# A change to a kernel

A Trainium2 kernel in raw Bass. Each change is traced through the code before it is run; then its result is given, and at the end why.

## The inputs

From the reference program:

~~~python
D_MODEL = 1024
BATCH = 1
SEQ = 512
DEPTH = 2
CHUNK = 64
N_MIXERS = 2
N_MLSTM = (DEPTH + 1) // 2
N_DIFF = DEPTH // 2
M_HEADS = 4
M_DK = D_MODEL // M_HEADS
M_DV = D_MODEL // M_HEADS
M_CONV = 4
M_IN_COLS = 2 * M_HEADS * M_DK + 2 * M_HEADS * M_DV + 2 * M_HEADS
D_HEADS = 8
D_HD = D_MODEL // (2 * D_HEADS)
D_VD = 2 * D_HD
D_IN_COLS = 3 * D_HEADS * D_VD
Q_BLOCK = 128
REL_BUCKETS = 32
REL_MAX_DIST = 128
D_FF = 2816
FFN_CONV = 3
LN_EPS = 1e-5
DEEPNORM_ALPHA = (2.0 * DEPTH) ** 0.25
DEEPNORM_BETA = (8.0 * DEPTH) ** -0.25
N_A = DEPTH // 2
N_B = DEPTH - N_A
N_VRES = max(N_A - 1, 0)
HEAD_DIM = 64
N_HEADS = D_MODEL // HEAD_DIM
D_FF_2 = 4 * D_MODEL
DECAY_LORA = 64
AAA_LORA = 64
MV_LORA = 32
GATE_LORA = 160
N_MOD = 6
NORM_EPS = 1e-6
GN_EPS = 64e-5
L2_EPS = 1e-12
_drawn_inputs = setup_inputs
def setup_inputs(seed=0):
    out = dict(first_inputs(seed))
    for name, value in second_inputs(seed + 1).items():
        if name != "x":
            out[name + "_2"] = value
    return out
def setup_inputs(seed=0):
    import zlib
    import numpy as np
    out = dict(_drawn_inputs(seed))
    spreads = {}
    factors = {'m_conv_b': 5.471,
     'm_norm_g': 8.0,
     'd_norm_g': 8.0,
     'f_conv_b': 4.06,
     'rw_w1_2': 8.0,
     'rw_w2_2': 8.0,
     'rw_kk_2': 4.665,
     'rw_ka_2': 4.245,
     'rw_lnw_2': 5.213,
     'rw_lnb_2': 8.0,
     'kv_norm_g_2': 8.0,
     'kv_mod_b_2': 8.0,
     'kv_kg_2': 8.0,
     'fx_qg_2': 8.0,
     'final_g_2': 2.73}
    for name, (base, spread) in spreads.items():
        noise = np.random.default_rng([zlib.crc32(name.encode()), seed]).standard_normal(out[name].shape)
        drawn = base * np.exp(spread * noise) if base else spread * noise
        out[name] = __import__('jax').numpy.asarray(drawn.astype(out[name].dtype))
    for name, factor in factors.items():
        out[name] = (out[name] * factor).astype(out[name].dtype)
    return out
~~~

## The kernel

This version passes the check below. Parts that the changes do not touch are left out, as marked.

~~~python
import math
from contextlib import ExitStack
import numpy as np
import concourse.bass as bass
from concourse import mybir
from concourse.alu_op_type import AluOpType as ALU
F32 = mybir.dt.float32
F32R = mybir.dt.float32r
ACT = mybir.ActivationFunctionType
AX = mybir.AxisListType.X
P = 128
D = 1024
S = 512
KT = D // P
TT = S // P
# ... lines 16 to 21 left out
DFF = 2816
# ... lines 23 to 25 left out
A_HEADS, A_VD = 8, 128
LAM_INIT = 0.8 - 0.6 * math.exp(-0.3 * 1)
HD = 64
CH = 64
# ... lines 30 to 33 left out
def shape_constants():
    i = np.arange(P)
    row, col = i[:, None], i[None, :]
    same = row // CH == col // CH
    ident = (row == col)
    flip = (row + col == P - 1)
    upto = (row <= col) & same
    causal_q = np.where(col > row, NEG, 0.0)
    causal_k = np.where(row > col, NEG, 0.0)
    before = (row < col) & same
    core = [ident, flip, causal_q, causal_k]
    up = []
    for lv in range(6):
# ... lines 47 to 55 stand in the diff
    bucket = sum((n >= s).astype(np.int64) for s in starts) + 16 * (dist > 0)
    onehot = (np.arange(32)[:, None] == bucket[None, :])
    cat = lambda xs: np.concatenate([x.astype(np.float32) for x in xs], axis=1)
    return cat(core), cat(wkv), onehot.astype(np.float32)
IN_NAMES = [
# ... lines 61 to 75 left out
class Signal:
    def __init__(self, nc, name):
        self.sem, self.name, self.n, self.named = nc.alloc_semaphore(name), name, 0, {}
    def up(self, *key):
        self.n += 1
        if key:
            self.mark(*key)
        return self.sem, 1
    def landed(self, *key):
# ... lines 85 to 92 left out
    def then_inc(self, sem, by):
        return self
QUIET = Quiet()
class Queue:
    def __init__(self, e, live):
        self.e, self.live, self.level = e, live, {}
    def wait_ge(self, signal, *key):
        if not self.live:
            return
        value = signal.named[key] if key else signal.n
        if value > self.level.get(signal.name, 0):
            self.level[signal.name] = value
            self.e.wait_ge(signal.sem, value)
    def matmul(self, out, l, r, start, stop):
        if not self.live:
            return QUIET
        return self.e.matmul(out, l, r, start=start, stop=stop, skip_group_check=True)
    def transpose(self, out, in_, ident):
        return self.e.transpose(out, in_, ident) if self.live else QUIET
    def activation(self, out, in_, f, **kw):
        return self.e.activation(out, in_, f, **kw) if self.live else QUIET
    def tensor_tensor(self, out, a, b, op):
        return self.e.tensor_tensor(out, a, b, op) if self.live else QUIET
# ... lines 116 to 141 left out
class Arena:
    def __init__(self, nc, base, end):
        self.nc, self.top, self.end = nc, base, end
    def take(self, name, shape, dtype=F32):
        at = -(-self.top // 64) * 64
        size = 4
        for n in shape[1:]:
            size *= n
        self.top = at + size
        assert self.top <= self.end, (name, self.top - self.end)
        return self.nc.alloc_sbuf_tensor_at(name, shape, dtype, offset=at)
class Linear:
    def __init__(self, name, kind, w, turns, at, kts=KT, r0=0, ada=None):
        self.name, self.kind, self.w, self.turns, self.at = name, kind, w, turns, at
# ... lines 156 to 168 left out
class Net:
    def __init__(self, nc, ctx, args, out, scratch):
        self.nc, self.a, self.out, self.scratch = nc, args, out, scratch
        self.T, self.V = Signal(nc, "tensor_done"), Signal(nc, "vector_done")
        self.A, self.G = Signal(nc, "scalar_done"), Signal(nc, "pool_done")
# ... lines 174 to 188 left out
        self.bank = [ctx.enter_context(nc.psum_tensor(f"bank{i}", [P, 512], F32)) for i in range(8)]
        self.layout()
        self.linears()
    def layout(self):
        ar = self.ar = Arena(self.nc, -(-self.nc.sbuf_base // 64) * 64, self.nc.sbuf_usable_end)
        take = ar.take
        self.ident_t = take("core_constants", [P, 4 * P])
        self.ident = self.ident_t[:, 0:P]
# ... lines 197 to 202 left out
        self.cols, at = {}, 0
# ... lines 204 to 209 left out
        self.X = take("x_natural", [P, TT, D])
# ... lines 211 to 239 left out
        for layer in range(2):
# ... lines 241 to 244 left out
            self.f.append(f)
# ... lines 246 to 252 left out
        self.d_vals, self.d_lam = take("d_vals", [A_HEADS, ROWS]), take("d_lam", [P, 4 * HD])
# ... lines 254 to 258 left out
        self.d_gain = take("d_gain", [P, KT])
# ... lines 260 to 262 left out
        self.r_tw, self.r_ta, self.r_sg = take("r_tw", [65, S]), take("r_ta", [65, S]), take("r_sg", [P, 2, S])
        mix = ar.top
        self.r_u = take("r_u", [P, KT, S])
        ar.top = base
        self.r_xj = take("r_xj", [P, KT, S])
# ... lines 268 to 281 stand in the diff
            self.w_tiles += [high_tiles[:, j, :] for j in range(28 - low_part)]
        ar.top = mix
        self.r_g2a, self.r_g2b, self.r_gb = take("r_g2a", [P, D]), take("r_g2b", [32, D]), take("r_gate_rows", [P, D])
        self.g = []
        for layer in range(2):
# ... lines 287 to 292 left out
            self.g.append({"gb": gb, "xn": xn, "hid": hid, "relu": take(f"g{layer}_relu", [P, 4, S])})
# ... lines 294 to 296 left out
        self.x_gain, self.x_f2 = take("x_gain", [P, 2, HD]), take("x_cum_parts", [P, S])
# ... lines 298 to 310 left out
        take = self.ar.take
# ... lines 312 to 314 left out
        take = self.ar.take
        return (take(f"{s}_gate_rows", [P, D]), [take(f"{s}_ln_g", [P, D]), take(f"{s}_ln_b", [P, D])],
                take(f"{s}_lnst", [P, TT, 16]))
    def linears(self):
# ... lines 319 to 325 left out
        def blocks(which, b0, n):
# ... lines 327 to 334 left out
        halves = lambda off: lambda i, q: (i + off) * 256 + q * DFF
# ... lines 336 to 341 left out
        up, down = a["f_w_up"], a["f_w_down"]
# ... lines 343 to 367 left out
        at = 0
# ... lines 369 to 374 left out
    def row(self, name):
# ... lines 376 to 400 left out
    def sync_program(self, sp):
        a = self.a
        sp.dma_start(self.ident_t[:], a["core_constants"]).then_inc(*self.core_in.landed("core"))
        at = 0
# ... lines 405 to 441 left out
        tiles = list(L.tiles())
        per = len(L.pieces)
# ... lines 444 to 451 left out
    def sp_ada(self, sp, b):
# ... lines 453 to 459 left out
        sp.dma_start(self.arow[0:1, :], bias.unsqueeze(0)).then_inc(*self.ada_row_in.landed(b))
    def act_split(self, a, w):
# ... lines 462 to 466 left out
        a.activation(hi, raw, ACT.Copy).then_inc(*self.A.up("w high", w))
# ... lines 468 to 548 left out
        self.free[7] = (self.A, "mod", b)
    def act_ada(self, a, b):
        at = self.ada_blocks[b][2]
        a.wait_ge(self.T, "ada", b)
        a.activation(self.mod[:, at:at + 4], self.bank[7][:, 0:4], ACT.Copy).then_inc(*self.A.up("mod", b))
# ... lines 554 to 603 left out
    def pe_turn(self, pe, st, src, ready=None):
        for f in range(KT):
# ... lines 606 to 610 left out
            m.then_inc(*self.T.up("turned", st, f))
            self.free[b] = (self.A, "full", st, f)
    def act_turn(self, a, st, scale, bias):
        for f in range(KT):
# ... lines 615 to 617 left out
            a.wait_ge(self.T, "turned", st, f)
# ... lines 619 to 621 left out
            if f % 2:
                a.wait_ge(self.A)
                a.activation(self.u[0][:, f, :], full, ACT.Copy).then_inc(*self.A.up("high", st, f))
# ... lines 625 to 634 left out
    def act_norm_rows(self, a, tiles, n):
        a.dma_start(tiles[0][:], self.row("ln_g")[n * D:(n + 1) * D].partition_broadcast(P)).then_inc(*self.stage_in.landed())
        a.dma_start(tiles[1][:], self.row("ln_b")[n * D:(n + 1) * D].partition_broadcast(P)).then_inc(*self.stage_in.landed("ln", n))
# ... lines 638 to 703 left out
    def pe_gates(self, pe, s, n, u, outs, rows, tiles):
        raw, nat, high, low = tiles
        pe.wait_ge(self.V, "gate parts", s)
        pe.wait_ge(self.V, "u", u, KT - 1)
# ... lines 708 to 716 left out
        for j, (out, c0) in enumerate(outs):
# ... lines 718 to 722 left out
            m.then_inc(*self.T.up("gates turned", s, j))
            self.free[j] = (self.V, "gates out", s, j)
    def dve_gates(self, v, s, n, outs, rows, tiles):
# ... lines 726 to 733 left out
        for j, (out, c0) in enumerate(outs):
            v.wait_ge(self.T, "gates turned", s, j)
            v.tensor_copy(out, self.bank[j][0:rows, :]).then_inc(*self.V.up("gates out", s, j))
    def dve_inv_sqrt(self, v, key, val, scale, eps):
        v.wait_ge(self.V)
        v.tensor_scalar(val, val, scale, eps, ALU.mult, ALU.add).then_inc(*self.V.up("var", key))
        v.wait_ge(self.A, "dev", key)
        v.reciprocal(val, val).then_inc(*self.V.up("rsqrt", key))
    def act_inv_sqrt(self, a, key, val):
        a.wait_ge(self.V, "var", key)
        a.activation(val, val, ACT.Sqrt).then_inc(*self.A.up("dev", key))
    def dve_normed(self, v, st, xn):
# ... lines 746 to 749 left out
        for t in (1, 3):
            v.tensor_scalar(xn[:, t, :], self.X[:, t, :], ss[:, t:t + 1], None, ALU.mult).then_inc(*self.V.up("normed", st, t))
# ... lines 752 to 892 left out
    def dve_m_gates(self, v):
        ig, lf, F, G, R, t0 = self.m_rows()
# ... lines 895 to 917 left out
    def act_m_gates(self, a):
        t0 = self.m_rows()[5]
# ... lines 920 to 922 left out
        a.activation(t0, t0, ACT.Ln, bias=1.0).then_inc(*self.A.up("m soft"))
        a.wait_ge(self.V, "m exps")
        a.activation(t0, t0, ACT.Exp, scale=-1.0).then_inc(*self.A.up())
    def pe_m_cell(self, pe):
        _, _, _, G, R, t0 = self.m_rows()
# ... lines 928 to 1152 left out
    def act_diff(self, a):
# ... lines 1154 to 1156 left out
        for i in range(4):
            for b in (0, 2):
                a.wait_ge(self.T, "sum", "d_qk", i, b)
                a.activation(self.d_qk[:, 4 * i + b, :], self.bank[b][:], ACT.Copy).then_inc(*self.A.up("got", "d_qk", i, b))
# ... lines 1161 to 1204 left out
        self.free[4] = self.free[5] = (self.V, "d vals")
# ... lines 1206 to 1226 left out
    def pe_d_turned(self, pe, g):
        i = g % TT
        z, bank = i % 2, self.bank[4 + i % 2]
# ... lines 1230 to 1234 left out
        m.then_inc(*self.T.up("d turned", g))
# ... lines 1236 to 1238 left out
        z, bank = i % 2, self.bank[6 + i % 2]
# ... lines 1240 to 1247 left out
    def act_diff_heads(self, a):
        a.dma_start(self.d_hot[:], self.a["bucket_onehot"]).then_inc(*self.stage_in.landed())
        a.dma_start(self.d_tab[:], self.a["rel_bias"]).then_inc(*self.stage_in.landed())
        a.dma_start(self.d_lam[:], self.row("d_lambda").partition_broadcast(P)).then_inc(*self.stage_in.landed("d in"))
# ... lines 1252 to 1260 left out
        for g in range(4 * A_HEADS + 2):
# ... lines 1262 to 1273 left out
            if 1 <= g <= 4 * A_HEADS:
                z, n = (g - 1) % 2, ((g - 1) % TT + 1) * P
                a.wait_ge(self.T, "d turned", g - 1)
                if g >= 3:
                    a.wait_ge(self.T, "d mixed", g - 3)
                a.activation(self.d_dt[:, z, 0:n], self.bank[4 + z][:, 0:n], ACT.Copy).then_inc(*self.A.up("d dt", g - 1))
# ... lines 1280 to 1286 left out
    def act_d_queries(self, a, h):
        if h:
            a.wait_ge(self.T, "d scores", 4 * h - 1, 1)
        a.activation(self.d_qh[:], self.d_qk[:, h, :], ACT.Copy, scale=HD ** -0.5).then_inc(*self.A.up("d queries", h))
# ... lines 1291 to 1294 left out
    def dve_diff_heads(self, v):
# ... lines 1296 to 1310 left out
        late = self.d_bias[HD:P, :].rearrange("p (h j) -> p h j", h=A_HEADS)[:, :, S - HD:S]
        v.wait_ge(self.stage_in, "d bias")
        v.memset(late, NEG).then_inc(*self.V.up("d bias"))
        for g in range(4 * A_HEADS + 2):
            h, i = divmod(g, TT)
            n, z = (i + 1) * P, i % 2
            if g < 4 * A_HEADS:
# ... lines 1318 to 1330 left out
                if g >= 2:
                    v.wait_ge(self.T, "d turned", g - 2)
# ... lines 1333 to 1345 left out
        for t in range(TT):
            x = self.d_o[:, t, :].rearrange("p (h d) -> p h d", h=A_HEADS)
            v.tensor_tensor(x, x, ss[:, 8 * t:8 * t + 8].unsqueeze(2).to_broadcast([P, A_HEADS, A_VD]), ALU.mult).then_inc(*self.V.up())
# ... lines 1349 to 1358 left out
    def pe_rwkv(self, pe):
        self.pe_normed(pe, "r")
        for f in range(KT):
# ... lines 1362 to 1366 left out
            m.then_inc(*self.T.up("turned", "r", f))
# ... lines 1368 to 1384 left out
        pe.wait_ge(self.stage_in, "r g2")
# ... lines 1386 to 1397 left out
    def act_rwkv(self, a):
# ... lines 1399 to 1405 left out
        for f in (0, 2, 4, 6):
            a.wait_ge(self.T, "turned", "r", f)
# ... lines 1408 to 1414 left out
        before = None
        for j, name, dst in self.r_linears():
            if before:
                a.wait_ge(self.T, "sum", before, 1, TT - 1)
            before = name
            for f in range(KT):
                a.wait_ge(self.V, "mixed", name, f)
                a.activation(self.u[0][:, f, :], self.stage[:, f % 2, :], ACT.Copy).then_inc(*self.A.up("high", name, f))
# ... lines 1423 to 1428 left out
        a.dma_start(self.r_g2b[:], self.a["rw_g2_2"][0, P:160, :]).then_inc(*self.stage_in.landed("r g2"))
# ... lines 1430 to 1435 left out
    def dve_rwkv(self, v):
# ... lines 1437 to 1442 left out
        for f in (1, 3, 5, 7):
            v.wait_ge(self.T, "turned", "r", f)
# ... lines 1445 to 1453 left out
        before = None
        for j, parts in self.r_loras():
            if before is not None:
                v.wait_ge(self.T, "r lora", before[0], before[1])
            before = (j, len(parts) - 1)
# ... lines 1459 to 1461 left out
        before = None
        for j, name, dst in self.r_linears():
            if before:
                v.wait_ge(self.T, "sum", before, 1, TT - 1)
            before = name
# ... lines 1467 to 1476 left out
        self.join(v, self.V, "r wkv start")
        self.dve_wkv(v)
        self.join(v, self.V, "r wkv end")
        for t in range(TT):
            for h in range(2):
                c = slice(512 * h, 512 * h + 512)
# ... lines 1483 to 1492 left out
    def pool_rwkv(self, g):
        self.join(g, self.G, "r lin start")
        self.join(g, self.G, "r wkv start")
        self.pool_wkv(g)
        self.join(g, self.G, "r wkv end")
        self.join(g, self.G, "r gated")
        self.join(g, self.G, "r end")
    def wkv_tiles(self):
        ring = self.aring[:].rearrange("p a n -> p (a n)")
        tiles = [ring[:, j * 512:(j + 1) * 512] for j in range(8)]
        take = iter(tiles + self.w_tiles)
        w, sm = WKV(), self.w_sm
# ... lines 1505 to 1517 stand in the diff
        self.joined(sp, "r wkv start")
        for p in range(8):
            if p == 0:
                self.sp_wkv_vectors(sp, 0)
# ... lines 1522 to 1527 left out
    def sp_wkv_vectors(self, sp, p):
        col = slice(p * P, (p + 1) * P)
# ... lines 1530 to 1532 left out
        for j, n in enumerate(("rw_kk_2", "rw_ka_2", "rw_rk_2")):
            sp.dma_start(self.w_par[:, j, :], self.row(n)[col].partition_broadcast(P)).then_inc(*self.wkv_par_in.landed())
# ... lines 1535 to 1541 left out
    def sp_wkv_states(self, sp, p):
        if p:
            sp.wait_ge(self.V, "w stored", p - 1)
        for j, n in enumerate(("rw_lnw_2", "rw_lnb_2")):
            src = self.row(n)[p * P:(p + 1) * P].partition_broadcast(P)
# ... lines 1547 to 1561 left out
    def act_wkv(self, a):
        w = self.wkv_tiles()
        a.dma_start(self.w_cst[:], self.a["wkv_constants"]).then_inc(*self.stage_in.landed("w const"))
# ... lines 1565 to 1577 left out
    def pe_w_vectors(self, pe, w, p):
# ... lines 1579 to 1592 left out
        pe.matmul(self.bank[3][:], w.same, w.SGM, True, True).then_inc(*self.T.up("w cum", p))
# ... lines 1594 to 1597 left out
        m.then_inc(*self.T.up("w chunk", p))
# ... lines 1599 to 1613 left out
        self.free[2], self.free[3] = (self.A, "w BT", p), (self.V, "w KT", p)
        yield
    def act_w_vectors(self, a, w, p):
# ... lines 1617 to 1636 left out
        a.activation(w.E4, w.E4, ACT.Exp, scale=-DECAY).then_inc(*self.A.up("w e4", p))
        a.wait_ge(self.T, "w chunk", p)
        if p >= 2:
            a.wait_ge(self.V, "w dm", p - 2)
        a.activation(o["decay"], self.bank[3][:, 0:8], ACT.Exp, scale=-DECAY).then_inc(*self.A.up("w decay", p))
# ... lines 1642 to 1648 stand in the diff
            a.wait_ge(self.T, "w late", p - 2, 1)
            a.wait_ge(self.V, "w tmp", p - 2)
        a.activation(quarters(o["V"]), self.r_v[:, :, p * P:(p + 1) * P], ACT.Copy).then_inc(*self.A.up())
        a.wait_ge(self.T, "w bt", p)
        a.activation(o["BT"], self.bank[2][:], ACT.Copy).then_inc(*self.A.up("w BT", p))
        yield
    def dve_w_vectors(self, v, w, p):
        o = w.sets[p % 2]
        col = slice(p * P, (p + 1) * P)
        Rs, Ks = self.r_r[:, :, col], self.r_k[:, :, col]
        wide = lambda j: self.w_par[:, j, :].unsqueeze(1).to_broadcast([P, TT, P])
# ... lines 1660 to 1663 left out
        v.tensor_tensor(quarters(KKn), Ks, wide(0), ALU.mult).then_inc(*self.V.up())
# ... lines 1665 to 1667 left out
        v.tensor_tensor(quarters(KM), quarters(KKn), quarters(KKn), ALU.mult).then_inc(*self.V.up())
# ... lines 1669 to 1683 left out
        v.scalar_tensor_tensor(quarters(KM), quarters(w.AV), -1.0, wide(1), ALU.add, ALU.mult).then_inc(*self.V.up())
        v.wait_ge(self.V)
        v.scalar_tensor_tensor(quarters(KM), quarters(KM), 1.0, Ks, ALU.add, ALU.mult).then_inc(*self.V.up("w km", p))
# ... lines 1687 to 1690 left out
        v.scalar_tensor_tensor(o["At"], KKn, -1.0, w.E3, ALU.mult, ALU.mult).then_inc(*self.V.up("w at", p))
        v.wait_ge(self.A, "w e1", p)
        v.tensor_tensor(quarters(w.E1), Rs, quarters(w.E1), ALU.mult).then_inc(*self.V.up("w rt", p))
        yield
        v.tensor_tensor(w.AV, w.AV, KKn, ALU.mult).then_inc(*self.V.up())
        v.wait_ge(self.V)
        v.wait_ge(self.A, "w e2", p)
        v.wait_ge(self.T, "w chunk", p)
        v.tensor_tensor(w.SGM, w.AV, w.E2, ALU.mult).then_inc(*self.V.up())
# ... lines 1700 to 1706 stand in the diff
            v.wait_ge(self.T, "w late", p - 2, 1)
        v.wait_ge(self.A, "w e4", p)
        v.tensor_tensor(o["Bh"], w.AV, w.E4, ALU.mult).then_inc(*self.V.up())
        v.wait_ge(self.T, "w bt", p)
        v.tensor_copy(o["KT"], self.bank[3][:]).then_inc(*self.V.up("w KT", p))
# ... lines 1712 to 1714 left out
    def pool_w_vectors(self, g, w, p):
# ... lines 1716 to 1722 left out
        g.wait_ge(self.V, "w at", p)
        g.tensor_tensor(quarters(w.E3), Rs, quarters(w.KM), ALU.mult).then_inc(*self.G.up())
        g.wait_ge(self.G)
        g.tensor_tensor(quarters(w.E3), quarters(w.E3), self.w_par[:, 2, :].unsqueeze(1).to_broadcast([P, TT, P]),
                        ALU.mult).then_inc(*self.G.up("w bonus", p))
        g.wait_ge(self.A, "w e4", p)
        if p >= 2:
            g.wait_ge(self.T, "w late", p - 2, 1)
        g.tensor_tensor(o["Kh"], w.KM, w.E4, ALU.mult).then_inc(*self.G.up("w kh", p))
        yield
        yield
# ... lines 1734 to 1762 stand in the diff
        for l in range(1, 6):
            for h, hd in enumerate(w.heads):
                if l == 1:
                    pe.wait_ge(self.A, "w t0", p, h)
                else:
# ... lines 1768 to 1817 stand in the diff
                for c in range(2):
                    cr, b = hs(c), self.bank[6 + c]
                    am, an = slice(t * HD, t * HD + HD), slice(256 + t * HD, 256 + t * HD + HD)
                    bh, kh = quarters(o["Bh"])[cr, t, hs(h)], quarters(o["Kh"])[cr, t, hs(h)]
                    pe.matmul(b[hs(h), am], gh[cr, t, 1, :], bh, True, True)
                    pe.matmul(b[hs(h), an], bh, gh[cr, t, 0, :], True, False)
# ... lines 1824 to 1830 stand in the diff
        o = w.sets[p % 2]
        yield
# ... lines 1833 to 1849 stand in the diff
                *self.A.up("w r", p, h))
            yield
        for h, hd in enumerate(w.heads):
            a.wait_ge(self.T, "w gh", p, h)
            a.activation(hd["X"], self.bank[h][:], ACT.Copy).then_inc(*self.A.up("w gh", p, h))
# ... lines 1855 to 1857 left out
        a.wait_ge(self.T, "w late", p, 1)
        if p:
            a.wait_ge(self.V, "w stored", p - 1)
        a.activation(w.Y.rearrange("p (t h d) -> p h t d", t=TT, h=2),
                     self.bank[4][:].rearrange("p (h t d) -> p h t d", h=2, t=TT), ACT.Copy).then_inc(*self.A.up("w Y", p))
# ... lines 1863 to 1880 stand in the diff
        for l in range(1, 6):
            yield
            yield
            for h, hd in enumerate(w.heads):
# ... lines 1885 to 1894 stand in the diff
        if p:
            v.wait_ge(self.T, "w st", p - 1, 7)
        v.wait_ge(self.A, "w decay", p)
        v.tensor_tensor(w.MT.rearrange("p (c d) -> p c d", c=8), w.stack.unsqueeze(1).to_broadcast([P, 8, HD]),
                        o["decay"].unsqueeze(2).to_broadcast([P, 8, HD]), ALU.mult).then_inc(*self.V.up("w dm", p))
        for _ in range(4):
            yield
        mt, nt = [x.rearrange("p (t c d) -> p t c d", t=TT, c=2) for x in (w.MT, w.NC)]
# ... lines 1903 to 1921 stand in the diff
                if l < 5:
                    if l > 1:
# ... lines 1924 to 1930 stand in the diff
            yield
        for _ in range(9):
            yield
    def pe_w_states(self, pe, w, p):
        mt = w.MT.rearrange("p (c d) -> p c d", c=8)
        S_all = self.w_sall
        for c in range(8):
# ... lines 1938 to 1940 left out
            else:
                pe.wait_ge(self.V, "w nc", p, 1)
                pe.wait_ge(self.A, "w Y", p)
            pe.wait_ge(*self.free[b])
            for h in range(2):
                m = pe.matmul(self.bank[b][hs(h), 0:HD], mt[hs(h), c, :], S_all[hs(h), c, :], True, True)
# ... lines 1947 to 1952 left out
        for c in range(8):
            t, half = divmod(c, 2)
            for h in range(2):
                oc = t * P + HD * h
                m = pe.matmul(self.bank[4 + h][hs(half), oc:oc + HD], w.QT[hs(h), t * P + HD * half:t * P + HD * half + HD],
                              S_all[hs(h), c, :], True, True)
        m.then_inc(*self.T.up("w q", p))
        self.free[4], self.free[5] = (self.V, "w y", p, 0), (self.V, "w y", p, 1)
        for _ in range(6):
            yield
    def act_w_states(self, a, w, p):
# ... lines 1964 to 1966 left out
        for g in range(8):
            a.wait_ge(self.A)
            a.activation(self.small[:, 0:64], groups(w.Y)[:, g, :], ACT.Square, accum_out=w.var[:, g:g + 1]).then_inc(*self.A.up())
# ... lines 1970 to 1975 left out
    def dve_w_states(self, v, w, p):
        o = w.sets[p % 2]
        Y, tmp, S_all = w.Y, w.tmp, self.w_sall
# ... lines 1979 to 1981 left out
        v.tensor_tensor(groups(tmp), groups(o["V"]), each(o["bonus"]), ALU.mult).then_inc(*self.V.up("w tmp", p))
        for c in range(8):
            v.wait_ge(self.T, "w st", p, c)
            v.tensor_tensor(S_all[:, c + 1, :], self.bank[4 + c % 2][:, 0:HD], nt[:, c, :], ALU.add).then_inc(*self.V.up("w s", p, c))
# ... lines 1986 to 1988 left out
        v.wait_ge(self.A, "w Y", p)
        for h in range(2):
            y = quarters(Y)[:, :, hs(h)]
            v.tensor_tensor(y, y, quarters(self.bank[4 + h][:])[:, :, hs(h)], ALU.add).then_inc(*self.V.up("w y", p, h))
        v.wait_ge(self.V)
        v.tensor_reduce(w.mu, groups(Y), ALU.add).then_inc(*self.V.up())
        v.wait_ge(self.V)
        v.tensor_scalar(w.mu, w.mu, -1.0 / HD, None, ALU.mult).then_inc(*self.V.up())
        yield
        v.wait_ge(self.V)
        v.tensor_tensor(groups(Y), groups(Y), each(w.mu), ALU.add).then_inc(*self.V.up("w centred", p))
# ... lines 2000 to 2003 left out
        v.tensor_tensor(groups(Y), groups(Y), each(w.var), ALU.mult).then_inc(*self.V.up())
# ... lines 2005 to 2007 left out
        v.tensor_tensor(quarters(Y), quarters(Y), wide(0), ALU.mult).then_inc(*self.V.up())
        v.wait_ge(self.V)
        v.tensor_tensor(quarters(Y), quarters(Y), wide(1), ALU.add).then_inc(*self.V.up())
        yield
        v.wait_ge(self.V)
        v.tensor_tensor(self.r_r[:, :, p * P:(p + 1) * P], quarters(Y), quarters(tmp), ALU.add).then_inc(*self.V.up("w stored", p))
# ... lines 2014 to 2089 left out
    def act_fox(self, a):
# ... lines 2091 to 2093 left out
        a.dma_start(self.x_gain[:, 0, :], self.row("fx_qg_2").partition_broadcast(P)).then_inc(*self.stage_in.landed())
        a.dma_start(self.x_gain[:, 1, :], self.row("kv_kg_2").partition_broadcast(P)).then_inc(*self.stage_in.landed("gate w", "x"))
# ... lines 2096 to 2102 left out
        t0 = self.x_f[:, 1, :]
        a.wait_ge(self.V, "x abs")
        a.activation(t0, t0, ACT.Exp).then_inc(*self.A.up())
        a.wait_ge(self.A)
        a.activation(t0, t0, ACT.Ln, bias=1.0).then_inc(*self.A.up("x soft"))
        a.wait_ge(self.V, "u", "x q", KT - 1)
# ... lines 2109 to 2123 left out
    def dve_fox(self, v):
# ... lines 2125 to 2128 left out
        v.wait_ge(self.A, "full", "x kv", KT - 1)
# ... lines 2130 to 2140 left out
        for i in range(2):
            self.dve_ahead_all(v, "x_q", i)
            for t in range(TT):
# ... lines 2144 to 2148 left out
                v.tensor_reduce(sm[:, i * 8 + 16 * t:i * 8 + 16 * t + 8], sq.rearrange("p (g d) -> p g d", d=HD), ALU.add).then_inc(
# ... lines 2150 to 2171 left out
    def dve_forget(self, v):
        lf, t0 = self.x_f[:, 0, :], self.x_f[:, 1, :]
# ... lines 2174 to 2176 left out
        v.scalar_tensor_tensor(t0, lf, -1.0, lf, ALU.mult, ALU.min).then_inc(*self.V.up("x abs"))
# ... lines 2178 to 2181 left out
        v.tensor_tensor(lf, t0, lf, ALU.subtract).then_inc(*self.V.up())
        v.wait_ge(self.V)
        v.memset(t0, 1.0).then_inc(*self.V.up())
        v.memset(self.x_f2[:], 0.0).then_inc(*self.V.up())
        v.wait_ge(self.V)
        v.tensor_tensor_scan(self.x_cum[:], t0, lf, 0.0, ALU.mult, ALU.add).then_inc(*self.V.up())
# ... lines 2188 to 2192 left out
        v.tensor_scalar(self.x_gain[:, 0, :], self.x_gain[:, 0, :], HD ** -0.5, None, ALU.mult).then_inc(*self.V.up())
# ... lines 2194 to 2205 left out
    def pe_x_turned(self, pe, p):
        for src, b, signal, key, free in ((self.x_qn, 4, self.V, "x qn", (self.A, "x qt", p - 1)),
                                          (self.x_kn, 5, self.G, "x kn", (self.V, "x kt", p - 1))):
            pe.wait_ge(signal, key, p)
# ... lines 2210 to 2213 left out
        m.then_inc(*self.T.up("x turned", p))
        self.free[4], self.free[5] = (self.A, "x qt", p), (self.V, "x kt", p)
    def pe_x_scores(self, pe, p, u):
        g, (hh, i) = 8 * p + u, divmod(u, TT)
        rows, n, bank = slice(HD * hh, HD * hh + HD), (i + 1) * P, self.bank[u % 2]
        if u == 0:
            pe.wait_ge(self.A, "x qt", p)
# ... lines 2221 to 2225 left out
        pe.matmul(bank[:, n - P:n], self.ident, self.causal_q, False, True).then_inc(*self.T.up("x scores", g))
# ... lines 2227 to 2262 left out
    def act_x_taken(self, a, p):
        a.wait_ge(self.T, "x turned", p)
        if p:
            a.wait_ge(self.T, "x scores", 8 * p - 1)
        a.activation(self.x_qt[:], self.bank[4][:], ACT.Copy).then_inc(*self.A.up("x qt", p))
# ... lines 2268 to 2270 left out
    def dve_x_queries(self, v, p):
        if p:
            v.wait_ge(self.T, "x turned", p - 1)
# ... lines 2274 to 2278 left out
        v.tensor_tensor(flat, flat, self.x_gain[:, 0, :].unsqueeze(1).to_broadcast([P, 8, HD]), ALU.mult).then_inc(*self.V.up("x qn", p))
    def pool_x_keys(self, g, p):
        if p:
            g.wait_ge(self.T, "x turned", p - 1)
# ... lines 2283 to 2287 left out
        g.tensor_tensor(flat, flat, self.x_gain[:, 1, :].unsqueeze(1).to_broadcast([P, 8, HD]), ALU.mult).then_inc(*self.G.up("x kn", p))
    def dve_x_taken(self, v, p):
        v.wait_ge(self.T, "x turned", p)
# ... lines 2291 to 2297 left out
    def dve_fox_heads(self, v):
        sm = self.x_sm
        v.tensor_copy(self.x_ones[:], self.ones[:]).then_inc(*self.V.up())
        v.tensor_tensor(self.x_pick[:], self.ident[:, 0:16], self.ident[:, 32:48], ALU.add).then_inc(*self.V.up())
# ... lines 2302 to 2334 left out
    def act_final(self, a):
        a.dma_start(self.z_g[:], self.row("final_g_2").partition_broadcast(P)).then_inc(*self.stage_in.landed("final"))
# ... lines 2337 to 2394 left out
        self.pool_rwkv(g)
        self.pool_mlp(g, 0)
        self.pool_fox(g)
        self.pool_mlp(g, 1)
class WKV:
# ... lines 2400 to 2405 stand in the diff
    return column.unsqueeze(2).to_broadcast([P, 8, HD])
def ts(t):
    return slice(t * P, (t + 1) * P)
def hs(h):
    return slice(HD * h, HD * h + HD)
def window(*stages):
    runs = [[g, 0, n] for g, n in stages]
    if len(stages) == 3:
        next(stages[-1][0])
    while runs:
        run = min(runs, key=lambda x: (x[1] + 1) / x[2])
        try:
            next(run[0])
# ... lines 2419 to 2423 left out
def build(nc, inputs, outs):
    core, wkv, onehot = shape_constants()
    arrays = dict(inputs)
    arrays.update(core_constants=core, wkv_constants=wkv, bucket_onehot=onehot)
    args = {}
    for name, arr in arrays.items():
        args[name] = nc.dram_tensor("in_" + name, arr.shape, F32, kind="ExternalInput").ap()
# ... lines 2431 to 2443 left out
~~~

## The check

Each version is built for the chip and then run in the instruction-level simulator with its race detector on. The run must end, and the outputs must be finite and agree with the reference within bounds. A version can fail by a data race, a semaphore race, a deadlock, NaN or inf, wrong values, a read of memory that it has not written, or a refusal by the build. The simulator fills memory that was never written with NaN and refuses most reads of bytes that still belong to an earlier tile. The race detector takes semaphore waits and drains, with what follows from them, as order. Queue order serves between TensorE's matmuls and transposes, except in the row-tile case below; on another engine it does not order a compute instruction's write after an earlier compute instruction's read, whatever the distance. It also counts as data races, when nothing orders them, two engines on one PSUM bank and 32-partition quadrant, reads included; two matmuls from different row tiles of one tiling mode into one bank and quadrant; and two Pool instructions in which different Q7 cores both read or both write the same 16 partitions, the cores being counted from each operand's start partition. A wait on an engine's compute instruction covers its earlier compute instructions. Most reads of SBUF or PSUM bytes last written under another tensor's name are refused, padding included.

## Change 1, to the kernel above

~~~diff
--- before.py
+++ after.py
@@ -47,9 +47,10 @@
         b = 1 << lv
         pair = (row // (2 * b) == col // (2 * b))
         up.append(pair & (col % (2 * b) >= b) & (row % (2 * b) < b))
+    fold = lambda x: np.where(row[:, :] < CH, x[:, 0:CH], x[:, CH:P])
     stack = (row % HD == np.arange(HD)[None, :])
     chunk = (row // CH == np.arange(2)[None, :])
-    wkv = [upto, same, before, upto] + up + [stack, chunk]
+    wkv = [upto, same] + [fold(x) for x in [before, upto] + up] + [stack, chunk]
     dist = np.arange(ROWS) - (S - 1)
     n = np.abs(dist)
     starts = [1, 2, 3, 4, 5, 6, 7, 8, 12, 16, 23, 32, 46, 64, 91]
@@ -268,14 +269,14 @@
         self.r_w1, self.r_a1, self.r_g1 = take("r_w1", [P, KT, 64]), take("r_a1", [P, KT, 64]), take("r_g1", [P, KT, 160])
         assert ar.top <= lin
         ar.top = weights
-        self.w_cst = take("w_const", [P, 10 * P + HD + 2])
+        self.w_cst = take("w_const", [P, 6 * P + HD + 2])
         self.w_par, self.w_lnp, self.w_wa = take("w_par", [P, 3, P]), take("w_lnp", [P, 2, P]), take("w_wa", [65, 2, P])
         self.w_sall, self.w_sm = take("w_states", [P, 9, HD]), take("w_sm", [P, 96])
         low_part = min(28, (lin - ar.top) // 4 // S)
         self.w_low_tiles = take("w_tiles", [P, low_part, S])
         assert ar.top <= lin
         ar.top = mix
-        self.w_art, self.w_g = take("w_art", [P, 2, TT, 2, P]), take("w_g", [P, 2, 2, TT, 2, P])
+        self.w_art, self.w_g = take("w_art", [P, 2, TT, 2, P]), take("w_g", [P, 2, 2, TT, 2, CH])
         self.w_tiles = [self.w_low_tiles[:, j, :] for j in range(low_part)]
         if low_part < 28:
             high_tiles = take("w_tiles_high", [P, 28 - low_part, S])
@@ -1505,13 +1506,17 @@
         w.sets = [dict(At=next(take), BT=next(take), KT=next(take), Bh=next(take), Kh=next(take), V=next(take),
                        ART=self.w_art[:, s], decay=sm[:, 8 * s:8 * s + 8], bonus=sm[:, 16 + 8 * s:24 + 8 * s]) for s in range(2)]
         w.SGM, w.AV, w.LC, w.E1, w.E2, w.E3, w.E4, w.KKn, w.KM = [next(take) for _ in range(9)]
-        w.heads = [dict(G1=self.w_g[:, h, 0], G2=self.w_g[:, h, 1], T=next(take), W=next(take), X=next(take),
-                        Bl=[next(take), next(take)]) for h in range(2)]
+        halves = lambda tile: (tile[:, 0:TT * CH], tile[:, TT * CH:])
+        w.heads = []
+        for h in range(2):
+            (T, W), Bl = halves(next(take)), halves(next(take))
+            w.heads.append(dict(G1=self.w_g[:, h, 0], G2=self.w_g[:, h, 1], T=chunks(T), W=chunks(W), Bl=[chunks(x) for x in Bl],
+                                X=next(take), R2=next(take)))
         w.Y, w.QT, w.MT, w.NC, w.tmp = [next(take) for _ in range(5)]
         cst = self.w_cst
-        w.upto, w.same, w.both = cst[:, 0:P], cst[:, P:2 * P], cst[:, 2 * P:4 * P]
-        w.up = [cst[:, (4 + l) * P:(5 + l) * P] for l in range(6)]
-        w.stack, w.chunk = cst[:, 10 * P:10 * P + HD], cst[:, 10 * P + HD:10 * P + HD + 2]
+        w.upto, w.same, w.both = cst[:, 0:P], cst[:, P:2 * P], cst[:, 2 * P:3 * P]
+        w.up = [cst[:, 3 * P + l * CH:3 * P + (l + 1) * CH] for l in range(6)]
+        w.stack, w.chunk = cst[:, 6 * P:6 * P + HD], cst[:, 6 * P + HD:6 * P + HD + 2]
         w.n2, w.mu, w.var = sm[:, 32:40], sm[:, 40:48], sm[:, 48:56]
         return w
     def sp_wkv(self, sp):
@@ -1642,7 +1647,7 @@
         yield
         a.wait_ge(self.T, "w rt", p)
         if p >= 2:
-            a.wait_ge(self.T, "w G", p - 2, 1, 1)
+            a.wait_ge(self.T, "w G", p - 2, 1)
         a.activation(o["ART"][:, :, 0, :], quarters(self.bank[2][:]), ACT.Copy).then_inc(*self.A.up("w art", p))
         yield
         if p >= 2:
@@ -1700,7 +1705,7 @@
         v.tensor_tensor(w.LC, KM, w.E2, ALU.mult).then_inc(*self.V.up())
         v.wait_ge(self.T, "w rt", p)
         if p >= 2:
-            v.wait_ge(self.T, "w G", p - 2, 1, 1)
+            v.wait_ge(self.T, "w G", p - 2, 1)
         v.tensor_copy(o["ART"][:, :, 1, :], quarters(self.bank[3][:])).then_inc(*self.V.up("w art", p))
         yield
         if p >= 2:
@@ -1734,29 +1739,29 @@
     def pe_w_inverse(self, pe, w, p):
         o = w.sets[p % 2]
         V = quarters(o["V"])
+        blocks = [(t, hs(c), slice(t * CH, (t + 1) * CH)) for t in range(TT) for c in range(2)]
         pe.wait_ge(self.A, "w BT", p)
         pe.wait_ge(self.V, "w vectors", p)
         pe.wait_ge(self.G, "w kh", p)
         for h, hd in enumerate(w.heads):
+            for b in (4 + h, 6 + h):
+                if b in self.free:
+                    pe.wait_ge(*self.free[b])
             for t in range(TT):
-                z = t // 2
-                rhs = o["ART"][hs(h), t, :, :].rearrange("p a t -> p (a t)")
-                half = slice((t % 2) * 256, (t % 2) * 256 + 256)
-                for b in (4 + z, 6 + z):
-                    if b in self.free and t % 2 == 0:
-                        pe.wait_ge(*self.free[b])
-                pe.matmul(self.bank[4 + z][:, half], o["BT"][hs(h), ts(t)], rhs, True, True)
-                m = pe.matmul(self.bank[6 + z][:, half], o["KT"][hs(h), ts(t)], rhs, True, True)
-                if t % 2:
-                    m.then_inc(*self.T.up("w G", p, h, z))
-                    self.free[4 + z], self.free[6 + z] = (self.V, "w g1", p, h, z), (self.V, "w g2", p, h, z)
+                for c in range(2):
+                    rhs = o["ART"][hs(h), t, :, hs(c)]
+                    at = slice(t * P + CH * c, t * P + CH * c + CH)
+                    pe.matmul(self.bank[4 + h][hs(c), ts(t)], o["BT"][hs(h), at], rhs, True, True)
+                    m = pe.matmul(self.bank[6 + h][hs(c), ts(t)], o["KT"][hs(h), at], rhs, True, True)
+            m.then_inc(*self.T.up("w G", p, h))
+            self.free[4 + h], self.free[6 + h] = (self.V, "w g1", p, h), (self.V, "w g2", p, h)
             yield
         for h, hd in enumerate(w.heads):
             pe.wait_ge(self.V, "w w", p, h, 0)
             if h in self.free:
                 pe.wait_ge(*self.free[h])
-            for t in range(TT):
-                m = pe.transpose(self.bank[h][:, ts(t)], hd["W"][:, ts(t)], self.ident)
+            for t, c, at in blocks:
+                m = pe.matmul(self.bank[h][c, at], hd["W"][c, t, :], self.ident[c, c], True, True)
             m.then_inc(*self.T.up("w t0", p, h))
             self.free[h] = (self.A, "w t0", p, h)
             yield
@@ -1768,50 +1773,52 @@
                     pe.wait_ge(self.V, "w t", p, h, l - 1)
                 pe.wait_ge(self.G, "w bl", p, h, l)
                 pe.wait_ge(*self.free[6 + h])
-                for t in range(TT):
-                    m = pe.matmul(self.bank[6 + h][:, ts(t)], hd["Bl"][l % 2][:, ts(t)], hd["T"][:, ts(t)], True, True)
+                for t, c, at in blocks:
+                    m = pe.matmul(self.bank[6 + h][c, at], hd["Bl"][l % 2][c, t, :], hd["T"][c, t, :], True, True)
                 m.then_inc(*self.T.up("w x", p, h, l))
                 self.free[6 + h] = (self.A, "w x", p, h, l)
                 yield
             for h, hd in enumerate(w.heads):
+                X = chunks(hd["X"][:, 0:TT * CH])
                 pe.wait_ge(self.A, "w x", p, h, l)
                 pe.wait_ge(self.V, "w w", p, h, l - 1)
                 if l < 5:
                     pe.wait_ge(*self.free[h])
-                    for t in range(TT):
-                        m = pe.matmul(self.bank[h][:, ts(t)], hd["W"][:, ts(t)], hd["X"][:, ts(t)], True, True)
+                    for t, c, at in blocks:
+                        m = pe.matmul(self.bank[h][c, at], hd["W"][c, t, :], X[c, t, :], True, True)
                     m.then_inc(*self.T.up("w tx", p, h, l))
                     self.free[h] = (self.V, "w t", p, h, l)
-                for t in range(TT):
-                    m = pe.matmul(self.bank[6 + h][:, ts(t)], hd["X"][:, ts(t)], hd["W"][:, ts(t)], True, True)
+                for t, c, at in blocks:
+                    m = pe.matmul(self.bank[6 + h][c, at], X[c, t, :], hd["W"][c, t, :], True, True)
                 m.then_inc(*self.T.up("w wx", p, h, l))
                 self.free[6 + h] = (self.V, "w w", p, h, l)
                 yield
         for h, hd in enumerate(w.heads):
             pe.wait_ge(self.V, "w w", p, h, 5)
             pe.wait_ge(*self.free[h])
-            for t in range(TT):
-                m = pe.matmul(self.bank[h][:, t * HD:(t + 1) * HD], hd["G2"][:, t, 0, :], V[:, t, hs(h)], True, True)
+            for t, c, at in blocks:
+                m = pe.matmul(self.bank[h][c, at], hd["G2"][c, t, 0, :], V[c, t, hs(h)], True, True)
             m.then_inc(*self.T.up("w r", p, h))
             self.free[h] = (self.A, "w r", p, h)
             yield
         for h, hd in enumerate(w.heads):
             pe.wait_ge(self.A, "w r", p, h)
-            for t in range(TT):
-                m = pe.matmul(self.bank[h][:, ts(t)], hd["W"][:, ts(t)], hd["Bl"][0][:, ts(t)], True, True)
+            for t, c, at in blocks:
+                m = pe.matmul(self.bank[h][c, ts(t)], hd["W"][c, t, :], hd["R2"][c, ts(t)], True, True)
             m.then_inc(*self.T.up("w gh", p, h))
             self.free[h] = (self.A, "w gh", p, h)
             yield
         for h, hd in enumerate(w.heads):
             gh = hd["X"].rearrange("p (t a d) -> p t a d", t=TT, a=2)
             pe.wait_ge(self.A, "w gh", p, h)
-            for b in (4, 5, 6, 7):
+            for b in (0, 4, 5, 6, 7):
                 pe.wait_ge(*self.free[b])
-            for t in range(TT):
+            for t, c, at in blocks:
                 oc = slice(h * 256 + t * HD, h * 256 + t * HD + HD)
-                pe.matmul(self.bank[4][:, oc], hd["G1"][:, t, 1, :], gh[:, t, 0, :], True, False)
-                pe.matmul(self.bank[4][:, oc], hd["G2"][:, t, 1, :], V[:, t, hs(h)], False, True)
-                m = pe.matmul(self.bank[5][hs(h), ts(t)], gh[:, t, 1, :], hd["G1"][:, t, 1, :], True, True)
+                pe.matmul(self.bank[4][c, oc], hd["G1"][c, t, 1, :], gh[c, t, 0, :], True, False)
+                pe.matmul(self.bank[4][c, oc], hd["G2"][c, t, 1, :], V[c, t, hs(h)], False, True)
+                turned = self.bank[0 if c.start else 5]
+                m = pe.matmul(turned[hs(h), at], gh[c, t, 1, :], hd["G1"][c, t, 1, :], True, True)
             m.then_inc(*self.T.up("w late g", p, h))
             yield
             for t in range(TT):
@@ -1824,7 +1831,7 @@
                     m = pe.matmul(b[hs(h), an], kh, V[cr, t, hs(h)], False, True)
             m.then_inc(*self.T.up("w late", p, h))
             yield
-        self.free[4], self.free[5] = (self.A, "w Y", p), (self.V, "w qt", p)
+        self.free[4], self.free[5], self.free[0] = (self.A, "w Y", p), (self.V, "w qt", p, 0), (self.V, "w qt", p, 1)
         self.free[6], self.free[7] = (self.V, "w nc", p, 0), (self.V, "w nc", p, 1)
         yield
     def act_w_inverse(self, a, w, p):
@@ -1833,17 +1840,19 @@
         yield
         for h, hd in enumerate(w.heads):
             a.wait_ge(self.T, "w t0", p, h)
-            a.activation(hd["T"], self.bank[h][:], ACT.Copy).then_inc(*self.A.up("w t0", p, h))
+            a.activation(hd["T"], chunks(self.bank[h][:, 0:TT * CH]), ACT.Copy).then_inc(*self.A.up("w t0", p, h))
             yield
         for l in range(1, 6):
             for h, hd in enumerate(w.heads):
                 a.wait_ge(self.T, "w x", p, h, l)
-                a.activation(hd["X"], self.bank[6 + h][:], ACT.Copy).then_inc(*self.A.up("w x", p, h, l))
+                a.activation(hd["X"][:, 0:TT * CH], self.bank[6 + h][:, 0:TT * CH], ACT.Copy).then_inc(*self.A.up("w x", p, h, l))
                 yield
             yield
             yield
         for h, hd in enumerate(w.heads):
-            R2 = hd["Bl"][0].rearrange("p (t a d) -> p t a d", t=TT, a=2)
+            R2 = hd["R2"].rearrange("p (t a d) -> p t a d", t=TT, a=2)
+            if p:
+                a.wait_ge(self.T, "w gh", p - 1, h)
             a.activation(R2[:, :, 1, :], quarters(o["At"])[:, :, hs(h)], ACT.Copy).then_inc(*self.A.up())
             a.wait_ge(self.T, "w r", p, h)
             a.activation(R2[:, :, 0, :], self.bank[h][:, 0:256].rearrange("p (t d) -> p t d", t=TT), ACT.Copy).then_inc(
@@ -1863,18 +1872,18 @@
         yield
     def dve_w_inverse(self, v, w, p):
         o = w.sets[p % 2]
-        spread = lambda mask: mask.unsqueeze(1).to_broadcast([P, TT, P])
+        spread = lambda mask: mask.unsqueeze(1).to_broadcast([P, TT, mask.shape[1]])
         for h, hd in enumerate(w.heads):
-            for z in range(2):
-                v.wait_ge(self.T, "w G", p, h, z)
-                for g, b, key in (("G1", 4 + z, "w g1"), ("G2", 6 + z, "w g2")):
-                    v.tensor_tensor(hd[g][:, 2 * z:2 * z + 2, :, :].rearrange("p t a s -> p t (a s)"),
-                                    self.bank[b][:].rearrange("p (t s) -> p t s", t=2),
-                                    w.both.unsqueeze(1).to_broadcast([P, 2, 2 * P]), ALU.mult).then_inc(*self.V.up(key, p, h, z))
+            v.wait_ge(self.T, "w G", p, h)
+            if p:
+                v.wait_ge(self.T, "w late g", p - 1, h)
+            for g, b, key in (("G1", 4 + h, "w g1"), ("G2", 6 + h, "w g2")):
+                v.tensor_tensor(hd[g].rearrange("p t a s -> p t (a s)"), quarters(self.bank[b][:]), spread(w.both), ALU.mult).then_inc(
+                    *self.V.up(key, p, h))
             v.wait_ge(self.V)
-            v.tensor_tensor(quarters(hd["W"]), hd["G1"][:, :, 0, :], spread(w.up[0]), ALU.mult).then_inc(*self.V.up())
+            v.tensor_tensor(hd["W"], hd["G1"][:, :, 0, :], spread(w.up[0]), ALU.mult).then_inc(*self.V.up())
             v.wait_ge(self.V)
-            v.tensor_tensor(quarters(hd["W"]), quarters(hd["W"]), spread(self.ident), ALU.add).then_inc(*self.V.up("w w", p, h, 0))
+            v.tensor_tensor(hd["W"], hd["W"], spread(w.stack), ALU.add).then_inc(*self.V.up("w w", p, h, 0))
             yield
         yield
         yield
@@ -1885,10 +1894,10 @@
                 if l < 5:
                     v.wait_ge(self.T, "w tx", p, h, l)
                     v.wait_ge(self.V)
-                    v.tensor_tensor(hd["T"], hd["T"], self.bank[h][:], ALU.add).then_inc(*self.V.up("w t", p, h, l))
+                    v.tensor_tensor(hd["T"], hd["T"], chunks(self.bank[h][:, 0:TT * CH]), ALU.add).then_inc(*self.V.up("w t", p, h, l))
                 v.wait_ge(self.T, "w wx", p, h, l)
                 v.wait_ge(self.V)
-                v.tensor_tensor(hd["W"], hd["W"], self.bank[6 + h][:], ALU.add).then_inc(*self.V.up("w w", p, h, l))
+                v.tensor_tensor(hd["W"], hd["W"], chunks(self.bank[6 + h][:, 0:TT * CH]), ALU.add).then_inc(*self.V.up("w w", p, h, l))
                 yield
         for _ in range(4):
             yield
@@ -1903,19 +1912,19 @@
         v.wait_ge(self.T, "w late", p, 1)
         v.wait_ge(self.V)
         for c in range(2):
-            if c == 1:
-                v.tensor_tensor(quarters(w.QT), quarters(self.bank[5][:]), o["ART"][:, :, 1, :], ALU.add).then_inc(*self.V.up("w qt", p))
+            v.tensor_tensor(quarters(w.QT)[:, :, hs(c)], chunks(self.bank[0 if c else 5][:, 0:TT * CH]), o["ART"][:, :, 1, hs(c)],
+                            ALU.add).then_inc(*self.V.up("w qt", p, c))
             part = lambda x: self.bank[6 + c][:, x:x + 256].rearrange("p (t d) -> p t d", t=TT)
             v.tensor_tensor(mt[:, :, c, :], mt[:, :, c, :], part(0), ALU.add).then_inc(*self.V.up())
             v.tensor_copy(nt[:, :, c, :], part(256)).then_inc(*self.V.up("w nc", p, c))
         yield
     def pool_w_inverse(self, g, w, p):
-        spread = lambda mask: mask.unsqueeze(1).to_broadcast([P, TT, P])
+        spread = lambda mask: mask.unsqueeze(1).to_broadcast([P, TT, CH])
         yield
         yield
         for h, hd in enumerate(w.heads):
             g.wait_ge(self.V, "w w", p, h, 0)
-            g.tensor_tensor(quarters(hd["Bl"][1]), hd["G1"][:, :, 0, :], spread(w.up[1]), ALU.mult).then_inc(*self.G.up("w bl", p, h, 1))
+            g.tensor_tensor(hd["Bl"][1], hd["G1"][:, :, 0, :], spread(w.up[1]), ALU.mult).then_inc(*self.G.up("w bl", p, h, 1))
             yield
         for l in range(1, 6):
             for h, hd in enumerate(w.heads):
@@ -1924,7 +1933,7 @@
                         g.wait_ge(self.T, "w x", p, h, l - 1)
                     elif p:
                         g.wait_ge(self.T, "w gh", p - 1, h)
-                    g.tensor_tensor(quarters(hd["Bl"][(l + 1) % 2]), hd["G1"][:, :, 0, :], spread(w.up[l + 1]), ALU.mult).then_inc(
+                    g.tensor_tensor(hd["Bl"][(l + 1) % 2], hd["G1"][:, :, 0, :], spread(w.up[l + 1]), ALU.mult).then_inc(
                         *self.G.up("w bl", p, h, l + 1))
                 yield
             yield
@@ -2400,6 +2409,8 @@
     pass
 def quarters(tile):
     return tile.rearrange("p (t d) -> p t d", t=TT)
+def chunks(tile):
+    return tile.rearrange("p (t d) -> p t d", t=TT)
 def groups(tile):
     return tile.rearrange("p (g d) -> p g d", d=HD)
 def each(column):
~~~

### Trace

Step 1. Hunks in order.
- `shape_constants`: `fold` packs eight 128-wide masks into 64 columns each.
- layout: `w_cst` goes from 10P+66 to 6P+66 columns, and `w_g` from a last dimension of P to CH.
- `wkv_tiles`: T/W share one 512-column tile and the two Bl share another. R2 gets its own tile, and the constant slices move.
- `act_w_vectors`, `dve_w_vectors`: key `"w G", p-2, 1`.
- `pe_w_inverse`: G goes to banks 4+h and 6+h, with 64x64 blocks throughout. Bank 0 takes the c=1 half of the QT product, and `free[0]` is added.
- `act_w_inverse`: 256-column copies, and R2 with a new wait.
- `dve_w_inverse`: one G step per head, `w.stack` as identity, and QT in two halves.
- `pool_w_inverse`: 64-wide Bl.
- `chunks` helper.

Step 2. Do the constants line up? The array is 2·128 + 8·64 + 64 + 2 = 834 columns, and the tile is 6·128+66 = 834. `w.both` is columns 256 to 383: before, then upto, 64 each. `w.up[5]` ends at 384+384 = 768 = 6P, where `w.stack` begins. The largest level has 2b = 64, so each `up` mask stays inside its 64-block and `fold` loses nothing. `w.stack` is row % 64 == col, which is the folded identity. `row[:, :] < CH` has shape (128,1) and broadcasts over (128,64). All consistent.

Step 3. Space and tile count. Per pair of sets 12 tiles, then 9, then 2·4, then 5: 34, from 8+28 = 36. `w_cst` shrinks by 4·128·4 = 2048 bytes, exactly one [P,512] tile, so `ar.top <= lin` still holds. At `mix`, `w_art` and `w_g` take 8192 bytes each. The later `r_g2a`, `r_g2b` and `r_gb` cover 12288 bytes, still inside those two, so the high tiles meet no new neighbour there.

Step 4. G matmul. lhsT `BT[hs(h), at]` is [64,64], and `at` for t=1, c=1 is 192:256. rhs `ART[hs(h), t, :, hs(c)]` is [64,2,64]. The output `bank[4+h][hs(c), ts(t)]` is [64,128]. The moving operand has two free dimensions and the output one, both 128 elements in all. It is a legal strided pattern from partition hs(h). Whether the builder insists on equal dimension lists is not shown, so a small risk stays. The order (a, s) matches `rearrange("p t a s -> p t (a s)")` and the `both` mask. For t=0..3 and c=0,1 all 512 columns of all 128 partitions are written, so DVE reads nothing stale.

Step 5. Do row tiles collide in G? Head 0 is row tile 0 into banks 4 and 6; head 1 is row tile 64 into banks 5 and 7. Each bank has one row tile. Entry waits on `free[4+h]` and `free[6+h]`, which are DVE or ACT evacuations, divide it from older row tiles. While DVE reads banks 4 and 6 for head 0, PE writes 5 and 7.

Step 6. Inverse loops. `bank[h][c, at]` and `bank[6 + h][c, at]` have both operands at partitions c and output at partitions c. Row tile 0 writes quadrants 0-1 and row tile 64 writes 2-3, so no quadrant is shared. The PSUM page of the Trainium skill says different quadrants of a bank may be accessed at the same time. On bank 6+h, w x waits for `"w g2"` or the last `"w w"`, and w wx waits for ACT's `"w x"`. The transpose became `W[c,t,:].T @ ident[c,c]`, and `ident[c,c]` is a 64x64 identity for both c. Correct.

Step 7. Overwrites of SBUF. W at p is written after DVE's `"w G", p, h`, which follows PE's `"w gh", p-1` read. T is written by ACT after `"w t0", p`, later than every PE read of p-1. Does DVE overwrite G1 while Pool of p-1 still reads it for Bl level 5? PE waited for `"w bl", p-1, h, 5` before `"w late g", p-1, h`, and DVE now waits for that key. Closed by transitivity. Bl[1] at p waits for `"w w", p, h, 0`, which follows `"w G", p`, hence PE's l=5 read at p-1. For l=2..4 the Pool wait on `"w x", l-1` covers the reader of the same slot.

Step 8. R2. ACT writes its a=1 half after `a.wait_ge(self.T, "w gh", p - 1, h)`, the only prior reader. At p=0 there is none. The `At` read comes after `"w x", p, h, 5`, behind PE's waits on `"w vectors"`. The a=0 half follows `"w r"`. Both halves fill 512 columns before `R2[c, ts(t)]` is read. X takes 256 columns in the loop, then all 512 from `bank[h][:]`, which w gh fills for both c.

Step 9. Late products. Bank 4: row tile c writes quadrants of c, start then accumulate on the same columns, with no other open group in that quadrant. The QT product takes operands at c and output at hs(h), which would mix row tiles in one quadrant if both c used one bank. `turned = self.bank[0 if c.start else 5]` gives c=0 bank 5 and c=1 bank 0, one row tile each. Is bank 0 free? Head 0 waits for `free[0] = (A, "w gh", p, 0)`, which reads `bank[0]` whole. That also orders the earlier row-tile-0 write before the new row-tile-64 write. Head 1 uses other quadrants. Values: [d, s] at rows hs(h), columns t·64.

Step 10. Evacuation of QT. DVE waits for `"w late", p, 1`, after both heads' products. c=0 reads bank 5 columns 0:256 into `quarters(w.QT)[:, :, 0:64]`, c=1 reads bank 0 into 64:128. The ART slices match at [P,4,64], and one operand is PSUM. `free[5]` is `"w qt", p, 0` and `free[0]` is `"w qt", p, 1`. Pair p+1's `"w t0"` waits through `if h in self.free`. States waits for `"w nc", p, 1`, which comes after both QT halves. The printed vector-stage lines use banks 2 and 3; left-out lines there cannot be judged.

Step 11. Can the new waits close a cycle? `"w late g", p-1` and `"w gh", p-1` precede in PE's queue everything their waiters need from the inverse of pair p. `"w qt", p, 1` needs only `"w late", p`, before PE's t0 of p+1. G now waits for fewer banks at once. The yields keep their number, so the interleaving stands. ART overwrites wait for `"w G", p-2, 1`, the last G increment of that pair.

Step 12. Weighing. Arithmetic, masks, bank quadrants and buffer reuse all close. The riskiest access is the c=1 QT product in bank 0, closed by `for b in (0, 4, 5, 6, 7)` with the bank choice in `turned`, and by `free[0] = (self.V, "w qt", p, 1)` afterwards. What remains is the builder's view of the [64,2,64] operand and left-out users of bank 0 or of changed keys. The forecast is a pass.

Verdict before the run: it passes the check (chance of passing: 86 in 100).

### Result

The version passed the check. It also gave the right result on a Trainium2 chip.

## Why change 1 passed

A near version failed with a data race:

~~~text
PsumBankConflict: PSUM bank conflict (core 0): PE WRITE(bank5) and the earlier PE WRITE(bank5) both use PSUM bank 5, partitions 0-31, and nothing orders them: the earlier instruction is PE instruction #6858 and engine PE is only synchronized with PE instructions through #6847. PSUM collision: two Tensor Engine matmuls from different row tiles (stationary operands at SBUF partitions 0 and 64, tiling mode 64x64) write the same PSUM bank quadrant (partitions 0-63 and 0-63) without ordering. The PE array runs different row tiles of one tiling mode concurrently; on trn2 this is NRT error 1004 (PSUM_COLLISION) at 4 or more fp32 columns per matmul and silently wrong sums at 1-2 columns.
[cut]
~~~

From that version to this one:

~~~diff
--- before.py
+++ after.py
@@ -1812,5 +1812,5 @@
             gh = hd["X"].rearrange("p (t a d) -> p t a d", t=TT, a=2)
             pe.wait_ge(self.A, "w gh", p, h)
-            for b in (4, 5, 6, 7):
+            for b in (0, 4, 5, 6, 7):
                 pe.wait_ge(*self.free[b])
             for t, c, at in blocks:
@@ -1818,5 +1818,6 @@
                 pe.matmul(self.bank[4][c, oc], hd["G1"][c, t, 1, :], gh[c, t, 0, :], True, False)
                 pe.matmul(self.bank[4][c, oc], hd["G2"][c, t, 1, :], V[c, t, hs(h)], False, True)
-                m = pe.matmul(self.bank[5][hs(h), t * P + c.start:t * P + c.stop], gh[c, t, 1, :], hd["G1"][c, t, 1, :], True, True)
+                turned = self.bank[0 if c.start else 5]
+                m = pe.matmul(turned[hs(h), at], gh[c, t, 1, :], hd["G1"][c, t, 1, :], True, True)
             m.then_inc(*self.T.up("w late g", p, h))
             yield
@@ -1831,5 +1832,5 @@
             m.then_inc(*self.T.up("w late", p, h))
             yield
-        self.free[4], self.free[5] = (self.A, "w Y", p), (self.V, "w qt", p)
+        self.free[4], self.free[5], self.free[0] = (self.A, "w Y", p), (self.V, "w qt", p, 0), (self.V, "w qt", p, 1)
         self.free[6], self.free[7] = (self.V, "w nc", p, 0), (self.V, "w nc", p, 1)
         yield
@@ -1912,6 +1913,6 @@
         v.wait_ge(self.V)
         for c in range(2):
-            if c == 1:
-                v.tensor_tensor(quarters(w.QT), quarters(self.bank[5][:]), o["ART"][:, :, 1, :], ALU.add).then_inc(*self.V.up("w qt", p))
+            v.tensor_tensor(quarters(w.QT)[:, :, hs(c)], chunks(self.bank[0 if c else 5][:, 0:TT * CH]), o["ART"][:, :, 1, hs(c)],
+                            ALU.add).then_inc(*self.V.up("w qt", p, c))
             part = lambda x: self.bank[6 + c][:, x:x + 256].rearrange("p (t d) -> p t d", t=TT)
             v.tensor_tensor(mt[:, :, c, :], mt[:, :, c, :], part(0), ALU.add).then_inc(*self.V.up())
~~~

The riskiest place is the product for `w.QT`. Its operands start at partition 0 for c=0 and 64 for c=1, while both outputs go to `hs(h)`. Two row tiles therefore aim at the same quadrants. The near version sent both to `self.bank[5][hs(h), ...]`, and its run reports this: stationary operands at partitions 0 and 64, tiling mode 64x64, bank 5, partitions 0-31, nothing ordering them.

`turned = self.bank[0 if c.start else 5]` leaves each bank one row tile in this step. Bank 0 earlier held `"w gh"`, whose row tile 0 wrote partitions 0-63. For head 0, `pe.wait_ge(self.A, "w gh", p, h)` makes PE wait for ACT's `"w gh"` copy of it before row tile 64 writes there. The 0 in `for b in (0, 4, 5, 6, 7)` names the same wait again, since `self.free[0]` is then `(self.A, "w gh", p, 0)`. Afterwards `self.free[0]` names `"w qt", p, 1`, the DVE read of bank 0, so the next pair's `"w t0"` waits for it.

The other block products write to partitions `c` (`bank[h][c, ...]`, `bank[6 + h][c, ...]`, `bank[4][c, oc]`) or give one row tile its own bank (G in 4+h and 6+h).

The deciding rule stands in the message and on the PSUM page of the Trainium skill: queue order does not serve between different row tiles of one tiling mode in one bank and quadrant.

The trace in hindsight. The forecast was right. Step 9 decided it: it found that one bank for both c "would mix row tiles in one quadrant", and closed this with `turned` and the wait on `free[0]`. Step 10 followed the evacuation into `"w qt", p, 0` and `"w qt", p, 1`. Steps 9 and 12 credit the wait on `free[0]`, but for head 0 the line before it, `pe.wait_ge(self.A, "w gh", p, h)`, already gives that order. Step 11's remark that G "now waits for fewer banks at once" holds per head: the old code waited on four banks (4+z and 6+z for both z) before a head's G was done, the new one on two (4+h and 6+h). Nothing rested on that. The pass settles step 4's doubt about the [64,2,64] operand, and the doubts of steps 10 and 12 about left-out lines, users of bank 0 and of changed keys among them.

To carry over. When a matmul is cut into 64x64 blocks, list for each output its bank and quadrants beside the operands' start partition. Where two row tiles meet in one bank and quadrant, look for separate banks, or for a wait on the evacuation of the earlier write.
